# A change to a kernel

A Trainium2 kernel in raw Bass. Each change is traced through the code before it is run; then its result is given, and at the end why.

## The inputs

From the reference program:

~~~python
D_MODEL = 1024
BATCH = 1
SEQ = 256
DEPTH = 2
DEC_BATCH = 8
DEC_SEQ = 1
PAST_LEN = 1024
PAGE_SIZE = 128
N_A_LAYERS = DEPTH // 2
N_B_LAYERS = DEPTH - N_A_LAYERS
D_PLE = 256
D_FF = 2816
EPS = 1e-6
SSM_EXPAND = 2
D_INNER = SSM_EXPAND * D_MODEL
SSM_HEAD_DIM = 64
SSM_HEADS = D_INNER // SSM_HEAD_DIM
SSM_GROUPS = 8
HEADS_PER_GROUP = SSM_HEADS // SSM_GROUPS
D_STATE = 128
CONV_W = 4
CONV_DIM = D_INNER + 2 * SSM_GROUPS * D_STATE
SSD_CHUNK = 128
ATT_HEAD_DIM = 64
ATT_HEADS = D_MODEL // ATT_HEAD_DIM
ATT_KV_HEADS = 4
ATT_GROUP = ATT_HEADS // ATT_KV_HEADS
WINDOW = 128
Q_BLOCK = 128
ROPE_THETA = 10000.0
kernel_name = "yoco_mamba2_swa_sink_macaron_decoder_step"
F32 = jnp.float32
~~~

The reference program's inputs, by name, type and shape:

~~~text
x_prompt: float32 [1, 256, 1024]
x_sample: float32 [8, 1, 1024]
state_ssm: float32 [1, 8, 32, 64, 128]
state_conv: float32 [1, 8, 3, 4096]
cache_k: float32 [8, 128, 4, 64]
cache_v: float32 [8, 128, 4, 64]
p_prompt: float32 [2, 1, 256, 256]
p_sample: float32 [2, 8, 1, 256]
ffn1_norm: float32 [2, 1024]
ffn1_wi: float32 [2, 1024, 5632]
ffn1_wo: float32 [2, 2816, 1024]
mix_norm: float32 [2, 1024]
ffn2_norm: float32 [2, 1024]
ffn2_wi: float32 [2, 1024, 5632]
ffn2_wo: float32 [2, 2816, 1024]
ple_norm: float32 [2, 1024]
ple_gate: float32 [2, 1024, 1024]
ple_proj: float32 [2, 256, 1024]
ssm_in: float32 [1, 1024, 6176]
ssm_conv_w: float32 [1, 4, 4096]
ssm_conv_b: float32 [1, 4096]
ssm_dt_bias: float32 [1, 32]
ssm_a_log: float32 [1, 32]
ssm_d: float32 [1, 32]
ssm_norm: float32 [1, 2048]
ssm_out: float32 [1, 2048, 1024]
kv_norm: float32 [1024]
w_kv: float32 [1024, 512]
k_norm: float32 [64]
w_q: float32 [1, 1024, 1024]
q_norm: float32 [1, 64]
attn_sinks: float32 [1, 16]
w_o: float32 [1, 1024, 1024]
~~~

## The kernel

This version passes the check below. Parts that the changes do not touch are left out, as marked.

~~~python
from contextlib import ExitStack
import numpy as np
import concourse.bass as bass
from concourse import mybir
F32 = mybir.dt.float32
F32R = mybir.dt.float32r
ACT = mybir.ActivationFunctionType
ALU = mybir.AluOpType
AX = mybir.AxisListType
P = 128
D = 1024
KT = D // P
T = 256
SEQS = 8
N = T + SEQS
FT = 2816 // P
EPS = 1e-6
HEADS = 32
XT = 16
# ... lines 20 to 22 left out
AH = 16
RING = 4
UNIT = KT * P
SCALE = 64 ** -0.5
# ... lines 27 to 41 left out
HREADY = {"f1o0": 0, "sout": FT, "f2o0": FT + XT, "f1o1": 2 * FT + XT, "o": 3 * FT + XT, "f2o1": 3 * FT + XT + 8}
C_ID, C_TRI, C_ONE, C_BLK, C_ROT, C_COS, C_SIN, C_MASK = 0, 128, 256, 384, 512, 640, 640 + N, 640 + 2 * N
# ... lines 44 to 46 left out
V_CW, V_CB, V_D, V_NG, V_ALOG, V_DTB, V_KN, V_QN, V_SINKD, V_SINK = 72, 200, 232, 248, 264, 265, 266, 267, 268, 269
NV = 269 + AH
# ... lines 49 to 55 left out
def trunk_kernel(nc, weights, xT, pT, cst, vec, convst, ssm0, kcT, vc_in, ck, cv,
                 y_out, ssm_p, conv_p, kv_p, ssm_s, conv_s, k_old, v_old, kv_new):
    dtx_rows = nc.dram_tensor("dtx_rows", (SEQS, XT * P), F32, kind="Internal").ap()
    with ExitStack() as ctx:
        def sb(name, shape, dt=F32):
            return ctx.enter_context(nc.sbuf_tensor(name, shape, dt))
        def sem(name):
            return ctx.enter_context(nc.semaphore(name))
# ... lines 64 to 72 left out
        hh = sb("hh", [P, FT, N], F32R)
        hl = sb("hl", [P, FT, N], F32R)
# ... lines 75 to 77 left out
        zs = sb("zs", [P, XT, N])
# ... lines 79 to 83 left out
        vs = sb("vs", [P, NV])
        avec = sb("avec", [P, 1])
        gsq = sb("gsq", [P, 2, N])
        small = sb("small", [P, 1024])
        bank = [ctx.enter_context(nc.psum_tensor(f"bank{b}", [P, 512], F32)) for b in range(8)]
        ident, tri, ones = cs[:, C_ID:C_ID + P], cs[:, C_TRI:C_TRI + P], cs[:, C_ONE:C_ONE + P]
        blk, rot = cs[:, C_BLK:C_BLK + P], cs[:, C_ROT:C_ROT + P]
        cosT, sinT, mask = cs[:, C_COS:C_COS + N], cs[:, C_SIN:C_SIN + N], cs[:, C_MASK:C_MASK + 384]
# ... lines 92 to 107 left out
        hh_ready = sem("hh_ready")
        hl_ready = sem("hl_ready")
# ... lines 110 to 116 left out
        dve_step = sem("dve_step")
# ... lines 118 to 169 left out
        roped = sem("roped")
        v_tr = sem("v_tr")
        v_tok = sem("v_tok")
        cache_in = sem("cache_in")
        old_out = sem("old_out")
        kv_out = sem("kv_out")
        dec_p = sem("dec_p")
        dec_d = sem("dec_d")
        dec_a = sem("dec_a")
        dec_a_go = sem("dec_a_go")
        s_done = sem("s_done")
        s_max = sem("s_max")
        s_exp = sem("s_exp")
# ... lines 183 to 190 stand in the diff
        dtT = [small[:, o_ + 32 * c:o_ + 32 * c + 32] for c in range(2)]
        o_ += 64
        da4 = [small[:, o_ + P * c:o_ + P * c + P] for c in range(2)]
        tok = sb("tok", [P, 2, 3, HEADS])
        da_bc = sb("da_bc", [P, SEQS, HEADS])
        da_d = sb("da_d", [P, XT, SEQS])
        dt_d = sb("dt_d", [P, XT, SEQS])
# ... lines 198 to 205 left out
        zf = zs[:, :, :].rearrange("p k n -> p (k n)")
# ... lines 207 to 209 left out
        csum = xact[:, :, T:N]
        hl_mid = hl[:, 10:16, :].rearrange("p k n -> p (k n)")
# ... lines 212 to 214 left out
        ident_r, mask_r = hl[:, 16, 0:P], hl[:, 16, P:2 * P]
        cum4 = hl[:, 17, 0:2 * P]
# ... lines 217 to 222 left out
        guf = gu[:, :, :].rearrange("p k n -> p (k n)")
        cbb = [guf[:, 256 * b:256 * b + 256] for b in range(2)]
        isc, h1 = guf[:, 512:768], guf[:, 768:1024]
        xraw = guf[:, 0:4 * 260].rearrange("p (k n) -> p k n", k=4)
        pj = xact[:, 0:8, :]
        qf, kf, vf = xact[:, 0:8, :], xact[:, 8:10, :], xact[:, 10:12, :]
        xf = xact[:, :, :].rearrange("p k n -> p (k n)")
# ... lines 230 to 240 stand in the diff
        def link(eng, step, count, ins):
            count[0] += 1
            ins.then_inc(step, 1)
            eng.wait_ge(step, count[0])
        @block.sync
        def _(sp):
            sp.dma_start(raw[:, 0, :], weights[0]).then_inc(raw_landed[0], 16)
            sp.dma_start(x[:, :, :], xT).then_inc(w_init, 16)
            sp.dma_start(vs[:, :], vec).then_inc(w_init, 16)
# ... lines 250 to 265 left out
        def _(pe):
            pe.sem_inc(unit_used, RING)
            def split_products(out, w, tile, rh, rl, start, stop):
                c = slice(tile * P, tile * P + P)
# ... lines 270 to 272 left out
            def unit_a(stage, i, j, b_wait=None, x_wait=False, rh=xh, rl=xl, kv_wait=False, banks=4):
# ... lines 274 to 279 left out
                for k in range(KT):
# ... lines 281 to 284 left out
                    mm = split_products(out[:, 0:N], s, k, rh[:, k, :], rl[:, k, :], k == 0, k == KT - 1)
                mm.then_inc(unit_used, 1)
            def sums(stage, b_wait=None):
# ... lines 288 to 292 left out
                for k in range(KT):
                    mm = pe.matmul(bank[4][:, 0:N], ones, sq3[:, k, :], start=k == 0, stop=k == KT - 1)
                mm.then_inc(sums_done, 1)
# ... lines 296 to 305 left out
            def head_sum_(n_):
                pe.wait_ge(head_sq, n_ + 1)
                if n_ > 0:
                    pe.wait_ge(head_var, n_)
                pe.matmul(bank[5][:, 0:N], blk, aw[:, n_ % 2, :], start=True, stop=True).then_inc(head_sum, 1)
            def head_rot(n_, tile):
                pe.wait_ge(head_n, n_ + 1)
                if n_ > 0:
                    pe.wait_ge(roped, n_)
# ... lines 315 to 318 left out
                    for j in range(RING):
                        unit_a(stage, i, j, **ops)
            def unit_b(stage, u, s, kt, where, order, first, hready):
                pe.wait_ge(lo_ready, u + 1)
                pe.wait_ge(hl_ready, hready)
                rh, rl = (hh[:, kt, :], hl[:, kt, :]) if isinstance(kt, int) else (
                    hh[:, bass.ds(kt, 1), :].rearrange("p a n -> p (a n)"), hl[:, bass.ds(kt, 1), :].rearrange("p a n -> p (a n)"))
# ... lines 326 to 331 stand in the diff
                h0_ = HREADY[stage]
                u, _, s = unit(U0[stage], 0, 0)
                unit_b(stage, u, s, 0, after, (4, 5, 6, 7, 0, 1, 2, 3), True, h0_ + 1)
                loops = (n - 3) // RING
                with pe.Fori(0, loops) as i:
                    for j in range(1, RING + 1):
                        u, _, s = unit(U0[stage], i, j)
# ... lines 339 to 343 left out
                pe.wait_ge(hl_ready, h0_ + n)
                for m in range(KT):
                    for j in (n - 2, n - 1):
                        mm = split_products(bank[m][:, 0:N], (U0[stage] + j) % RING, m, hh[:, j, :], hl[:, j, :], False, j == n - 1)
                    if m < KT - 1:
                        mm.then_inc(b_done, 1)
                mm.then_inc(unit_used, 2)
            def embed(stage, layer):
                pe.wait_ge(pl_ready, layer + 1)
                for j in range(2):
                    u, _, s = unit(U0[stage], 0, j)
                    pe.wait_ge(lo_ready, u + 1)
                    for m in range(4):
                        a = A0[stage] + 4 * j + m
                        pe.wait_ge(a_free, a + 1)
                        for k in range(2):
                            mm = split_products(bank[a % 4][:, 0:N], s, 2 * m + k, ph[:, k, :], pl[:, k, :], k == 0, k == 1)
                        mm.then_inc(unit_used if m == 3 else pj_done, 1)
            def chunk_in(k):
                g, c = k // 2, k % 2
                r = slice(128 * c, 128 * c + 128)
# ... lines 365 to 367 left out
                pe.transpose(bank[4][:, 128:256], xact[:, 16 + g, r], ident)
                pe.transpose(bank[4][:, 256:384], xact[:, 2 * g, r], ident)
                pe.transpose(bank[4][:, 384:512], xact[:, 2 * g + 1, r], ident).then_inc(ssd_in, 1)
# ... lines 371 to 374 left out
                pe.matmul(bank[5][:, 0:512], ident_r, mask_r.unsqueeze(1).to_broadcast([P, 4, P]), start=False, stop=True).then_inc(ssd_diff, 1)
            def chunk_out(k):
# ... lines 377 to 389 left out
                mm = pe.matmul(bank[3][:, 0:256], cbb[k % 2][:, 128:256], xte[k % 2], start=True, stop=True)
                if c == 1:
                    mm = pe.matmul(bank[3][:, 256:512], xact[:, 24 + g, 128:256], h1, start=True, stop=True)
                mm.then_inc(ssd_part, 1)
            def add_inter(g):
                pe.wait_ge(ssd_isc, g + 1)
                for n_ in range(2):
                    mm = pe.matmul(bank[6 + g % 2][:, 256 * n_ + 128:256 * n_ + 256], isc[:, 128 * n_:128 * n_ + 128], ident,
                                   start=False, stop=True, skip_group_check=True)
                mm.then_inc(ssd_tr, 1)
            def decode_state(q):
                pe.wait_ge(h0_landed[q % 4], 16 * (q // 4 + 1))
                for j in range(XT):
                    mm = pe.matmul(bank[2][:, 8 * j + q:8 * j + q + 1], h0buf[q % 4][:, 128 * j:128 * j + 128],
                                   c_d[:, j // 2, q:q + 1], start=True, stop=True)
                mm.then_inc(h0_used, 1)
            def norm_sums(g):
# ... lines 407 to 409 left out
                pe.matmul(bank[2][:, 0:N], ones, gsq[:, 0, :], start=True, stop=False)
                pe.matmul(bank[2][:, 0:N], ones, gsq[:, 1, :], start=False, stop=True).then_inc(gated_sum, 1)
# ... lines 412 to 420 left out
            pe.transpose(bank[4][:, 0:64], dd[:, 0:128], ident[0:64, 0:64])
            pe.transpose(bank[4][:, 64:128], dd[:, 128:256], ident[0:64, 0:64]).then_inc(pre_p, 1)
            z_unit(0)
            pe.wait_ge(pre_d, 1)
            for c in range(2):
                dta = da4[c][:, 0:HEADS]
                pe.matmul(bank[5][:, 64 * c:64 * c + 32], tri, dta, start=True, stop=True)
                pe.matmul(bank[5][:, 64 * c + 32:64 * c + 64], ones, dta, start=True, stop=True)
                mm = pe.matmul(bank[2][:, 128 * c:128 * c + 128], da4[c], tri, start=True, stop=True)
            mm.then_inc(pre_p, 1)
# ... lines 431 to 433 left out
            pe.matmul(bank[7][:, 0:256], ones[32:64, :], dgl[32:64], start=True, stop=True)
            pe.matmul(bank[6][:, 0:256], ones[0:32, :], dgl[0:32], start=True, stop=True)
            pe.matmul(bank[3][:, 0:64], ones, bc_d[:, :, :], start=True, stop=True).then_inc(pre_p, 1)
            pe.wait_ge(pre_d, 5)
            for s_ in range(2, SLOTS):
# ... lines 439 to 450 left out
                if s_ == SLOTS - 2:
                    pe.wait_ge(ssd_y, G)
                    for j in range(XT):
                        mm = pe.transpose(bank[3 + j // 4][0:SEQS, 128 * (j % 4):128 * (j % 4) + 128], dtx_d[:, j, :], ident)
                    mm.then_inc(dtx_tr, 1)
# ... lines 456 to 466 left out
            for t in range(KT + 3):
                if t < KT:
                    unit_a("q", 0, t, 3 if t < 4 else None, x_wait=(t == 0))
                if t == 0:
                    pe.wait_ge(b_free, 8 * 4)
                    for c in range(2):
                        for n_ in range(2):
                            mm = pe.transpose(bank[7][:, 256 * c + 128 * n_:256 * c + 128 * n_ + 128], vf[:, n_, 128 * c:128 * c + 128], ident)
                    mm.then_inc(v_tr, 1)
                if t == 1:
                    sums("q", 3)
                if t < KT + 2:
# ... lines 479 to 540 stand in the diff
            stage_b("f2o1", FT, "pg1")
            first_units_p("pg1", 5)
        @block.scalar
        def _(act):
            steps = [0]
            def round_unit(u, q, s):
                act.wait_ge(raw_landed[s], q * 16 + 16)
                act.wait_ge(unit_used, u + 1)
                act.activation(whi[:, s, :], raw[:, s, :], ACT.Copy).then_inc(hi_ready, 1)
# ... lines 550 to 560 left out
            def split_tile(m, gain, xh=xh):
                act.activation(xh[:, m, :], x[:, m, :], ACT.Copy, scale=vs[:, gain + m:gain + m + 1]).then_inc(xh_ready, 1)
# ... lines 563 to 573 left out
            def ffn_in(stage, out, ffn, aside=None):
# ... lines 575 to 577 left out
                def round_h(i, p):
                    act.wait_ge(h_ready, FT * ffn + 2 * i + p + 1)
                    dst = hh[:, p, :] if isinstance(i, int) else hh[:, bass.ds(2 * i + p, 1), :].rearrange("p a n -> p (a n)")
                    act.activation(dst, gu[:, 2 * p + 1, :], ACT.Copy).then_inc(hh_ready, 1)
# ... lines 582 to 613 left out
            def split_p(layer):
                act.wait_ge(p_landed, 16 * (layer + 1))
                act.activation(ph[:, :, :], gsq[:, :, :], ACT.Copy).then_inc(ph_ready, 1)
# ... lines 617 to 651 left out
            def conv_body(i, j0):
                for p in range(4):
                    ahead("sin", *((0, j0 + p) if isinstance(i, int) else (i - 1, j0 + p)))
                    first = isinstance(i, int) and p == 0
# ... lines 656 to 664 left out
            act.activation(xact[:, CT - 1, 0:T], xact[:, CT - 1, 0:T], ACT.Silu).then_inc(conv_act, 1)
# ... lines 666 to 669 left out
            act.activation(cum4, bank[2][:, 0:256], ACT.Copy).then_inc(pre_a, 1)
            act.wait_ge(pre_d, 4)
            act.activation(tok[:, :, :, :], tok[:, :, :, :], ACT.Exp).then_inc(pre_a, 1)
            ahead("sin", 0, 34)
            def select(k):
# ... lines 675 to 677 left out
                act.activation(diffLg[k % 2], diffL[c].bitcast(F32), ACT.Copy, scale=cs[:, C_SEL + g:C_SEL + g + 1]).then_inc(ssd_sel, 1)
# ... lines 679 to 681 left out
            act.activation(da_d[:, :, :], da_d[:, :, :], ACT.Exp)
            act.activation(da_bc[:, :, :], da_bc[:, :, :], ACT.Exp).then_inc(pre_a, 1)
            def zsilu(t0):
                act.wait_ge(a_free, A0["sin"] + 33 + t0 + 8 + 4)
                act.activation(zs[:, t0:t0 + 8, :], zs[:, t0:t0 + 8, :], ACT.Silu).then_inc(z_silu, 1)
            for s_ in range(2, SLOTS):
# ... lines 688 to 694 left out
                if 0 <= k < 2 * G:
# ... lines 696 to 700 left out
                    act.activation(Dm[k % 2], bank[5][:, 0:512], ACT.Exp).then_inc(ssd_exp, 1)
                if s_ in NORM_AT:
# ... lines 703 to 706 left out
                    act.activation(gsq[:, :, :], zs[:, 2 * g:2 * g + 2, :], ACT.Square).then_inc(gated_sq, 1)
                    if g % 4 == 3:
                        act.wait_ge(gated_var, g + 1)
                        v_ = xact[:, 2 * g - 6:2 * g + 1:2, :]
                        act.activation(v_, v_, ACT.Sqrt).then_inc(gated_std, 1)
                        for t in range(2 * g - 6, 2 * g + 2):
                            act.wait_ge(gn_ready, t + 1)
                            act.activation(hh[:, t, :], zs[:, t, :], ACT.Copy).then_inc(hh_ready, 1)
# ... lines 715 to 725 left out
            def kv_high():
                for m in range(KT):
                    act.activation(xh[:, m, :], x[:, m, :], ACT.Copy, scale=vs[:, G_KV + m:G_KV + m + 1]).then_inc(kvh_ready, 1)
            ffn_in("f1i1", "f1o1", 2, kv_high)
            for j in range(4):
                ahead("kv", 0, j)
            ahead_all("f1o1", FT)
            split_x(G_MIX + 8, 3, "f1o1", FT)
            for t in range(KT + 2):
                head_square(t, kf[:, t, :] if t < 2 else qf[:, t - 2, :], A0["kv"] + t if t < 2 else A0["q"] + t - 2)
                if t < KT:
                    ahead("q", 0, t)
# ... lines 738 to 755 stand in the diff
            ffn_in("f2i1", "f2o1", 3, lambda: split_p(1))
            ahead("pp1", 0, 0)
            ahead("pp1", 0, 1)
            ahead_all("f2o1", FT)
            split_x(G_PLE + 8, 5, "f2o1", FT)
            gates("pg1", 1, None)
        @block.vector
        def _(dve):
            steps = [0]
            def low_unit(u, q, s):
                dve.wait_ge(hi_ready, u + 1)
                dve.tensor_tensor(wlo[:, s, :], raw[:, s, :], whi[:, s, :].bitcast(F32), ALU.subtract).then_inc(lo_ready, 1)
# ... lines 768 to 778 left out
            def low_x(m, gain, n_, xh=xh, xl=xl):
                dve.wait_ge(xh_ready, n_ + m + 1)
                dve.scalar_tensor_tensor(out=xl[:, m, :], in0=x[:, m, :], scalar=vs[:, gain + m:gain + m + 1],
                                         in1=xh[:, m, :].bitcast(F32), op0=ALU.mult, op1=ALU.subtract).then_inc(xl_ready, 1)
            def add_b(stage, n, scale, gain, after):
                b = BSTAGE[stage]
                for m in range(KT):
# ... lines 786 to 789 left out
                    dve.scalar_tensor_tensor(out=x[:, m, :], in0=bank[m][:, 0:N], scalar=scale, in1=x[:, m, :],
                                             op0=ALU.mult, op1=ALU.add).then_inc(b_free, 1)
# ... lines 792 to 796 left out
            def row_factor(stage):
                dve.wait_ge(sums_done, NORM[stage] + 1)
                dve.tensor_scalar(rstd[:, :], bank[4][:, 0:N], 1.0 / D, EPS, ALU.mult, ALU.add).then_inc(var_ready, 1)
                dve.wait_ge(std_ready, NORM[stage] + 1)
                link(dve, dve_step, steps, dve.reciprocal(rstd[:, :], rstd[:, :]))
            def take(dst, stage, j, i=0, cols=slice(0, N), signal=True, banks=4):
                dve.wait_ge(unit_used, U0[stage] + j + 4 * i + 1 + RING)
                ins = dve.tensor_tensor(dst, bank[(A0[stage] + j) % banks][:, cols], rstd[:, cols], ALU.mult)
                return ins.then_inc(a_free, 1) if signal else ins
            def ffn_in(stage, out, ffn, aside=None):
# ... lines 807 to 814 left out
                def low_h(i, p):
                    dve.wait_ge(hh_ready, HREADY[out] + 2 * i + p + 1)
                    one = (lambda a: a[:, p, :]) if isinstance(i, int) else (lambda a: a[:, bass.ds(2 * i + p, 1), :].rearrange("p a n -> p (a n)"))
                    dve.tensor_tensor(one(hl), gu[:, 2 * p + 1, :], one(hh).bitcast(F32), ALU.subtract).then_inc(hl_ready, 1)
# ... lines 819 to 961 left out
            for c in range(2):
                dve.tensor_copy(dtT[c], bank[4][:, 64 * c + 32:64 * c + 64])
                ins = dve.tensor_copy(da4[c].rearrange("p (k h) -> p k h", k=4), bank[4][:, 64 * c:64 * c + 32].unsqueeze(1).to_broadcast([P, 4, HEADS]))
            ins.then_inc(pre_d, 1)
            for k in (0, 32):
                ins = dve.tensor_tensor(dgl[k:k + 32], ident[k:k + 32, k:k + 32].unsqueeze(1).to_broadcast([32, SEQS, HEADS]),
# ... lines 968 to 972 left out
            for k in range(3):
                link(dve, dve_step, steps, dve.tensor_tensor(cwork, convs[:, :, k, :], cw_(k), ALU.mult))
                ins = dve.tensor_tensor(csum, csum, cwork, ALU.add)
# ... lines 976 to 997 left out
            for k in (32, 96):
                ins = dve.tensor_tensor(cum4[k:k + 32], bank[2][k:k + 32, 0:256], cum4[k:k + 32].bitcast(F32), ALU.subtract)
            link(dve, dve_step, steps, ins)
            for c in range(2):
# ... lines 1002 to 1007 left out
                ins = dve.tensor_scalar(diffL[c][64:128], cum_[64:128], -1.0, None, ALU.mult)
# ... lines 1009 to 1013 left out
            for b in range(2):
                hs = slice(64 * b, 64 * b + 64)
                spread = lambda ps: ps[hs, 0:256].rearrange("p (s k b) -> p b k s", s=SEQS, b=2)[:, b]
                dve.tensor_copy(da_d[hs, :, :], spread(bank[6]))
                ins = dve.tensor_copy(dt_d[hs, :, :], spread(bank[7]))
# ... lines 1019 to 1063 left out
            def finish(g):
                dve.wait_ge(ssd_tr, g + 1)
                for n_ in range(2):
                    xt_ = xact[:, 2 * g + n_, 0:T]
                    ins = dve.scalar_tensor_tensor(out=xt_, in0=xt_, scalar=vs[:, V_D + 2 * g + n_:V_D + 2 * g + n_ + 1],
                                                   in1=bank[6 + g % 2][:, 256 * n_:256 * n_ + 256], op0=ALU.mult, op1=ALU.add)
                ins.then_inc(ssd_y, 1)
            def low_z(t):
                dve.wait_ge(hh_ready, HREADY["sout"] + t + 1)
                dve.tensor_tensor(hl[:, t, :], zs[:, t, :], hh[:, t, :].bitcast(F32), ALU.subtract).then_inc(hl_ready, 1)
            for s_ in range(2, SLOTS):
# ... lines 1075 to 1077 left out
                if s_ in NORM_AT:
# ... lines 1079 to 1081 left out
                    dve.tensor_tensor(zs[:, 2 * g:2 * g + 2, :], zs[:, 2 * g:2 * g + 2, :], xact[:, 2 * g:2 * g + 2, :], ALU.mult).then_inc(gated, 1)
# ... lines 1083 to 1091 left out
                if s_ in NORM_AT:
                    dve.wait_ge(gated_sum, g + 1)
                    dve.tensor_scalar(xact[:, 2 * g, :], bank[2][:, 0:N], 1.0 / 256, EPS, ALU.mult, ALU.add).then_inc(gated_var, 1)
                    if g % 4 == 3:
                        dve.wait_ge(gated_std, g // 4 + 1)
                        v_ = xact[:, 2 * g - 6:2 * g + 1:2, :]
                        link(dve, dve_step, steps, dve.reciprocal(v_, v_))
                        for t in range(2 * g - 6, 2 * g + 2):
                            dve.scalar_tensor_tensor(out=zs[:, t, :], in0=zs[:, t, :], scalar=vs[:, V_NG + t:V_NG + t + 1],
# ... lines 1101 to 1104 left out
                if s_ == SLOTS - 2:
                    dve.wait_ge(dtx_tr, 1)
                    for n_ in range(4):
                        ins = dve.tensor_copy(dtxt[:, 512 * n_:512 * n_ + 512], bank[3 + n_][0:SEQS, :])
                    ins.then_inc(dtx_row, 1)
# ... lines 1110 to 1117 left out
            for j in range(4):
                take((kf if j < 2 else vf)[:, j % 2, :], "kv", j)
# ... lines 1120 to 1122 left out
            for t in range(KT + 3):
                if t == 1:
                    head_norm(1, kf[:, 1, :], V_KN)
                    rope(0, kf[:, 0, :])
                    ahead("q", 0, 1)
                    row_factor("q")
                    take(qf[:, 0, :], "q", 0)
                    take(qf[:, 1, :], "q", 1)
                    dve.wait_ge(v_tr, 1)
                    dve.tensor_copy(vtok, bank[7][:, :].rearrange("p (c n) -> p c n", c=2)).then_inc(v_tok, 1)
                    continue
                if 2 <= t < KT:
                    take(qf[:, t, :], "q", t)
                if t < KT + 2:
                    head_norm(t, kf[:, 0, :] if t == 0 else qf[:, t - 2, :], V_KN if t == 0 else V_QN)
                if t > 1:
# ... lines 1139 to 1200 stand in the diff
            embed("pp1", 1)
            ahead_all("f2o1", FT)
            add_b("f2o1", FT, 0.5, G_PLE + 8, "pg1")
            gates("pg1", 1, None)
        @block.gpsimd
        def _(pool):
            steps = [0]
# ... lines 1208 to 1228 left out
            for q in range(SEQS):
# ... lines 1230 to 1232 left out
                pool.dma_start(lateB, dtx_rows[q:q + 1, :].to_broadcast([P, XT * P])).then_inc(late_in[1], 16)
                pool.wait_ge(late_in[0], 16 * (q + 1))
                pool.tensor_tensor(lateA.rearrange("p (h w) -> p h w", h=HEADS), lateA.rearrange("p (h w) -> p h w", h=HEADS),
                                   da_bc[:, q, :].unsqueeze(2).to_broadcast([P, HEADS, 64]), ALU.mult)
                pool.wait_ge(late_in[1], 16 * (q + 1))
                link(pool, pool_step, steps, pool.tensor_tensor(lateB.rearrange("p (g w) -> p g w", g=G), lateB.rearrange("p (g w) -> p g w", g=G),
                                                                b_d[:, :, q].unsqueeze(2).to_broadcast([P, G, 256]), ALU.mult))
                link(pool, pool_step, steps, pool.tensor_tensor(lateA, lateA, lateB, ALU.add))
# ... lines 1241 to 1243 left out
            pool.dma_start(kc, kcT).then_inc(cache_in, 16)
            pool.dma_start(vc, vc_in).then_inc(cache_in, 16)
            pool.wait_ge(roped, 2)
            pool.wait_ge(v_tok, 1)
            pool.dma_start(kv_p[0], kf[:, :, 128:256]).then_inc(kv_out, 16)
            pool.dma_start(kv_p[1], vf[:, :, 128:256]).then_inc(kv_out, 16)
            pool.dma_start(kv_new[0], kf[:, :, T:N]).then_inc(kv_out, 16)
            pool.dma_start(kv_new[1], vf[:, :, T:N]).then_inc(kv_out, 16)
# ... lines 1252 to 1265 left out
def columns(v):
    return v.reshape(-1, P).T
# ... lines 1268 to 1287 left out
def kernel(**inputs):
# ... lines 1289 to 1327 left out
    ins = {k: nc.dram_tensor(k, v_.shape, mybir.dt.from_np(v_.dtype), kind="ExternalInput").ap() for k, v_ in arrays.items()}
# ... lines 1329 to 1346 left out
~~~

## The check

Each version is built for the chip and then run in the instruction-level simulator with its race detector on. The run must end, and the outputs must be finite and agree with the reference within bounds. A version can fail by a data race, a semaphore race, a deadlock, NaN or inf, wrong values, a read of memory that it has not written, or a refusal by the build. The simulator fills memory that was never written with NaN and refuses most reads of bytes that still belong to an earlier tile. The race detector takes semaphore waits and drains, with what follows from them, as order. Queue order serves between TensorE's matmuls and transposes, except in the row-tile case below; on another engine it does not order a compute instruction's write after an earlier compute instruction's read, whatever the distance. It also counts as data races, when nothing orders them, two engines on one PSUM bank and 32-partition quadrant, reads included; two matmuls from different row tiles of one tiling mode into one bank and quadrant; and two Pool instructions in which different Q7 cores both read or both write the same 16 partitions, the cores being counted from each operand's start partition. A wait on an engine's compute instruction covers its earlier compute instructions. Most reads of SBUF or PSUM bytes last written under another tensor's name are refused, padding included.

## Change 1, to the kernel above

~~~diff
--- before.py
+++ after.py
@@ -183,8 +183,8 @@
         s_prob = sem("s_prob")
         p_tr = sem("p_tr")
         p_read = sem("p_read")
+        dec_o = sem("dec_o")
         pv_done = sem("pv_done")
-        o_read = sem("o_read")
         block = ctx.enter_context(nc.Block())
         dd = small[0:64, 0:N]
         o_ = N
@@ -230,11 +230,13 @@
         vtok = xf[:, 12 * N:12 * N + 512].rearrange("p (c n) -> p c n", c=2)
         kc = xf[:, 14 * N:14 * N + 2048].rearrange("p (k s w) -> p k s w", k=2, s=SEQS)
         vc = xf[:, 22 * N:22 * N + 2048].rearrange("p (s n) -> p s n", s=SEQS)
-        o32 = zs[:, 0:8, :]
-        sm = zs[:, 8:11, :].rearrange("p k n -> p (k n)")[:, 0:768].rearrange("p (b n) -> p b n", b=2)
-        pT_ = zs[:, 11:14, :].rearrange("p k n -> p (k n)")[:, 0:768].rearrange("p (b n) -> p b n", b=2)
+        o32 = zs[:, 0, 0:KT * SEQS].rearrange("p (k s) -> p k s", k=KT)
+        zb = zs[:, 8:16, :].rearrange("p k n -> p (k n)")
+        sm = [zb[:, 384 * b:384 * b + 384] for b in range(3)]
+        pT_ = [zb[:, 1152 + 384 * b:1536 + 384 * b] for b in range(2)]
         aw = gu
-        mx = small[:, 0:4]; nmx = small[:, 4:8]; rs = small[:, 8:12]; es = small[:, 12:16]; rr = small[:, 16:20]
+        mx, nmx, rs, es, rr = ([small[:, 6 * n_ + 2 * b:6 * n_ + 2 * b + 2] for b in range(3)] for n_ in range(5))
+        nsink = small[:, 30:30 + AH]
         dS = small[:, 128:128 + 129]; dP = small[:, 260:260 + 129]; sTd = small[:, 400:528]
         prod = small[:, 528:656]; dgP = small[:, 656:784]; pTd = small[:, 784:912]; od = small[:, 912:976]
         dm = small[:, 976:984]
@@ -326,6 +328,8 @@
                 for m in order:
                     if first and m == 0:
                         pe.wait_ge(a_free, A0[where] + 4)
+                    if first and m == 2 and stage == "o":
+                        pe.wait_ge(hl_ready, HREADY[stage] + KT)
                     mm = split_products(bank[m][:, 0:N], s, m, rh, rl, first, False)
                 mm.then_inc(unit_used, 1)
             def stage_b(stage, n, after):
@@ -479,62 +483,73 @@
                     head_sum_(t)
                 if t > 0:
                     head_rot(t - 1, kf[:, t - 1, :] if t < 3 else qf[:, t - 3, :])
-            pe.wait_ge(roped, 10)
-            pe.wait_ge(cache_in, 32)
-            for b in range(2):
-                hs = slice(64 * b, 64 * b + 64)
-                for q in range(SEQS):
-                    for kp in range(2):
-                        c_ = 8 * q + 4 * kp
-                        mm = pe.matmul(bank[4 + b][:, c_:c_ + 4], kc[hs, kp, q, :], qf[hs, 4 * kp:4 * kp + 4, T + q],
-                                       start=True, stop=True)
-            mm.then_inc(dec_p, 1)
-            pe.wait_ge(dec_d, 2)
-            pe.transpose(bank[6][:, 0:128], sTd, ident)
-            pe.matmul(bank[6][0:64, 128:129], prod[0:64, 0:64], ones[0:64, 0:1], start=True, stop=True)
-            pe.matmul(bank[7][64:128, 0:1], prod[64:128, 0:64], ones[64:128, 0:1], start=True, stop=True).then_inc(dec_p, 1)
-            pe.wait_ge(dec_d, 3)
-            pe.transpose(bank[6][:, 0:128], dP[:, 0:128], ident)
-            pe.matmul(bank[5][:, 0:128], ones, dgP, start=True, stop=True).then_inc(dec_p, 1)
-            pe.wait_ge(dec_d, 4)
-            for q in range(SEQS):
-                for kp in range(2):
+            def decode_step(n_):
+                if n_ == 0:
+                    pe.wait_ge(roped, 10)
+                    pe.wait_ge(cache_in, 32)
                     for b in range(2):
-                        c_ = 8 * q + 4 * kp
-                        mm = pe.matmul(bank[4][64 * b:64 * b + 64, c_:c_ + 4], vc[:, q, 64 * (2 * kp + b):64 * (2 * kp + b) + 64],
-                                       pTd[:, 64 * b + c_:64 * b + c_ + 4], start=True, stop=True)
-            mm.then_inc(dec_p, 1)
+                        hs = slice(64 * b, 64 * b + 64)
+                        for q in range(SEQS):
+                            for kp in range(2):
+                                c_ = 8 * q + 4 * kp
+                                mm = pe.matmul(bank[b][:, c_:c_ + 4], kc[hs, kp, q, :], qf[hs, 4 * kp:4 * kp + 4, T + q],
+                                               start=True, stop=True)
+                elif n_ == 1:
+                    pe.wait_ge(dec_d, 2)
+                    pe.transpose(bank[0][:, 128:256], sTd, ident)
+                    pe.matmul(bank[0][0:64, 256:257], prod[0:64, 0:64], ones[0:64, 0:1], start=True, stop=True)
+                    mm = pe.matmul(bank[1][64:128, 256:257], prod[64:128, 0:64], ones[64:128, 0:1], start=True, stop=True)
+                elif n_ == 2:
+                    pe.wait_ge(dec_d, 3)
+                    pe.transpose(bank[0][:, 128:256], dP[:, 0:128], ident)
+                    mm = pe.matmul(bank[1][:, 128:256], ones, dgP, start=True, stop=True)
+                else:
+                    pe.wait_ge(dec_d, 4)
+                    for q in range(SEQS):
+                        for kp in range(2):
+                            for b in range(2):
+                                c_ = 8 * q + 4 * kp
+                                mm = pe.matmul(bank[0][64 * b:64 * b + 64, c_:c_ + 4], vc[:, q, 64 * (2 * kp + b):64 * (2 * kp + b) + 64],
+                                               pTd[:, 64 * b + c_:64 * b + c_ + 4], start=True, stop=True)
+                mm.then_inc(dec_p, 1)
             def scores(e):
                 t, b = e // 2, e % 2
                 hs = slice(64 * b, 64 * b + 64)
-                if e < 2:
-                    pe.wait_ge(dec_d, 5)
-                else:
+                if e == 0:
+                    pe.wait_ge(roped, KT + 2)
+                if e >= 2:
                     pe.wait_ge(s_max, e - 1)
                 k = kf[hs, t // 4, :]
                 pe.matmul(bank[4 + b][:, 0:128], qf[hs, t, 0:128], k[:, 0:128], start=True, stop=True)
                 pe.matmul(bank[4 + b][:, 128:384], qf[hs, t, 128:256], k[:, 0:256], start=True, stop=True).then_inc(s_done, 1)
-            scores(0)
-            scores(1)
+            def transposes(e):
+                pe.wait_ge(s_prob, e + 1)
+                if e >= 2:
+                    pe.wait_ge(p_read, e - 1)
+                for n_ in range(3):
+                    mm = pe.transpose(bank[6 + e % 2][:, 128 * n_:128 * n_ + 128], sm[e % 3][:, 128 * n_:128 * n_ + 128], ident)
+                mm.then_inc(p_tr, 1)
+            def weighted_sum(e):
+                t, b = e // 2, e % 2
+                pe.wait_ge(p_read, e + 1)
+                if t >= 2 and b == 0:
+                    pe.wait_ge(hl_ready, HREADY["o"] + t - 1)
+                ob = bank[2 + t % 2][64 * b:64 * b + 64, :]
+                v_ = slice(64 * (2 * (t // 4) + b), 64 * (2 * (t // 4) + b) + 64)
+                pe.matmul(ob[:, 0:128], vtok[:, 0, v_], pT_[e % 2][:, 0:128], start=True, stop=True)
+                pe.matmul(ob[:, 128:256], vtok[:, 0, v_], pT_[e % 2][:, 128:256], start=True, stop=False)
+                pe.matmul(ob[:, 128:256], vtok[:, 1, v_], pT_[e % 2][:, 256:384], start=False, stop=True).then_inc(pv_done, 1)
             pe.wait_ge(v_tok, 1)
-            for e in range(AH):
-                t, b = e // 2, e % 2
-                pe.wait_ge(s_prob, e + 1)
-                if e > 0:
-                    pe.wait_ge(p_read, e)
-                for n_ in range(3):
-                    mm = pe.transpose(bank[6][:, 128 * n_:128 * n_ + 128], sm[:, b, 128 * n_:128 * n_ + 128], ident)
-                mm.then_inc(p_tr, 1)
-                if e + 2 < AH:
-                    scores(e + 2)
-                pe.wait_ge(p_read, e + 1)
-                if e > 0:
-                    pe.wait_ge(o_read, e)
-                ob = bank[7][64 * b:64 * b + 64, :]
-                v_ = slice(64 * (2 * (t // 4) + b), 64 * (2 * (t // 4) + b) + 64)
-                pe.matmul(ob[:, 0:128], vtok[:, 0, v_], pT_[:, b, 0:128], start=True, stop=True)
-                pe.matmul(ob[:, 128:256], vtok[:, 0, v_], pT_[:, b, 128:256], start=True, stop=False)
-                pe.matmul(ob[:, 128:256], vtok[:, 1, v_], pT_[:, b, 256:384], start=False, stop=True).then_inc(pv_done, 1)
+            for e in range(AH + 3):
+                if e < AH:
+                    scores(e)
+                if 0 <= e - 2 < AH:
+                    transposes(e - 2)
+                if 0 <= e - 3:
+                    weighted_sum(e - 3)
+                if e < 4:
+                    decode_step(e)
+            pe.wait_ge(dec_d, 5)
             stage_b("o", 8, "f2i1")
             ffn_in("f2i1", 4)
             embed("pp1", 1)
@@ -738,18 +753,26 @@
                 head_root(t)
                 if t == 1:
                     root("q")
-            act.wait_ge(dec_a_go, 1)
-            act.activation(dP, dS, ACT.Exp, bias=dm[:, 1:2], accum_out=dm[:, 2:3])
-            act.activation(dm[:, 3:4], dm[:, 1:2], ACT.Exp, bias=vs[:, V_SINKD:V_SINKD + 1]).then_inc(dec_a, 1)
-            for e in range(AH):
-                b = e % 2
-                act.wait_ge(s_max, e + 1)
-                act.activation(sm[:, b, 0:128], sm[:, b, 0:128], ACT.Exp, bias=nmx[:, 2 * b:2 * b + 1], accum_out=rs[:, 2 * b:2 * b + 1])
-                act.activation(sm[:, b, 128:384], sm[:, b, 128:384], ACT.Exp, bias=nmx[:, 2 * b + 1:2 * b + 2], accum_out=rs[:, 2 * b + 1:2 * b + 2])
-                act.activation(es[:, 2 * b:2 * b + 2], nmx[:, 2 * b:2 * b + 2], ACT.Exp, bias=vs[:, V_SINK + e:V_SINK + e + 1]).then_inc(s_exp, 1)
-            for t in range(KT):
-                act.wait_ge(o_read, 2 * t + 2)
-                act.activation(hh[:, t, :], o32[:, t, :], ACT.Copy).then_inc(hh_ready, 1)
+            def decode_exp():
+                act.wait_ge(dec_a_go, 1)
+                act.activation(dP, dS, ACT.Exp, bias=dm[:, 1:2], accum_out=dm[:, 2:3])
+                act.activation(dm[:, 3:4], dm[:, 1:2], ACT.Exp, bias=vs[:, V_SINKD:V_SINKD + 1]).then_inc(dec_a, 1)
+            for e in range(AH + 4):
+                if e == 2:
+                    decode_exp()
+                if e < AH:
+                    b = e % 3
+                    act.wait_ge(s_max, e + 1)
+                    act.activation(sm[b][:, 0:128], sm[b][:, 0:128], ACT.Exp, bias=nmx[b][:, 0:1], accum_out=rs[b][:, 0:1])
+                    act.activation(sm[b][:, 128:384], sm[b][:, 128:384], ACT.Exp, bias=nmx[b][:, 1:2], accum_out=rs[b][:, 1:2])
+                    act.activation(es[b], nmx[b], ACT.Exp, bias=vs[:, V_SINK + e:V_SINK + e + 1]).then_inc(s_exp, 1)
+                if e == 5:
+                    act.wait_ge(dec_d, 5)
+                    act.activation(hh[:, 0:KT, T:N], o32, ACT.Copy).then_inc(dec_o, 1)
+                if e >= 5 and e % 2 == 1:
+                    t = (e - 5) // 2
+                    act.wait_ge(pv_done, 2 * t + 2)
+                    act.activation(hh[:, t, 0:T], bank[2 + t % 2][:, 0:T], ACT.Copy).then_inc(hh_ready, 1)
             ahead_all("o", 8)
             split_x(G_F2 + 8, 4, "o", 8)
             act.dma_start(gsq[:, :, :], pT[1]).then_inc(p_landed, 16)
@@ -1139,62 +1162,80 @@
                     rope(t - 1, kf[:, 1, :] if t == 2 else qf[:, t - 3, :])
                 if t < KT:
                     ahead("q", 0, t)
-            dve.wait_ge(dec_p, 1)
-            dve.wait_ge(roped, 10)
-            dve.tensor_copy(sTd[:, 0:64], bank[4][:, 0:64])
-            dve.tensor_copy(sTd[:, 64:128], bank[5][:, 0:64]).then_inc(dec_d, 1)
-            dve.tensor_tensor(prod.rearrange("p (a b) -> p a b", a=2)[:, 0, :].rearrange("p (s k i) -> p s k i", s=SEQS, k=2),
-                              qf[:, :, T:N].rearrange("p (k i) s -> p s k i", k=2),
-                              kf[:, :, T:N].rearrange("p k s -> p s k").unsqueeze(3).to_broadcast([P, SEQS, 2, 4]), ALU.mult).then_inc(dec_d, 1)
-            dve.wait_ge(dec_p, 2)
-            dve.tensor_scalar(dS[:, 0:128], bank[6][:, 0:128], SCALE, None, ALU.mult)
-            dve.tensor_scalar(dS[0:64, 128:129], bank[6][0:64, 128:129], SCALE, None, ALU.mult)
-            link(dve, dve_step, steps, dve.tensor_scalar(dS[64:128, 128:129], bank[7][64:128, 0:1], SCALE, None, ALU.mult))
-            link(dve, dve_step, steps, dve.tensor_reduce(dm[:, 0:1], dS, AX.X, ALU.max))
-            link(dve, dve_step, steps, dve.tensor_scalar(dm[:, 0:1], dm[:, 0:1], vs[:, V_SINKD:V_SINKD + 1], None, ALU.max))
-            dve.tensor_scalar(dm[:, 1:2], dm[:, 0:1], -1.0, None, ALU.mult).then_inc(dec_a_go, 1)
-            dve.wait_ge(dec_a, 1)
-            link(dve, dve_step, steps, dve.tensor_tensor(dm[:, 4:5], dm[:, 2:3], dm[:, 3:4], ALU.add))
-            link(dve, dve_step, steps, dve.reciprocal(dm[:, 4:5], dm[:, 4:5]))
-            link(dve, dve_step, steps, dve.tensor_scalar(dP, dP, dm[:, 4:5], None, ALU.mult))
-            dve.tensor_scalar(dgP, ident, dP[:, 128:129], None, ALU.mult).then_inc(dec_d, 1)
-            dve.wait_ge(dec_p, 3)
-            dve.tensor_copy(pTd, bank[6][:, 0:128]).then_inc(dec_d, 1)
-            dve.wait_ge(dec_p, 4)
-            for b in range(2):
-                hs = slice(64 * b, 64 * b + 64)
-                od3 = od[hs, :].rearrange("p (s k i) -> p s k i", s=SEQS, k=2)
-                link(dve, dve_step, steps, dve.tensor_tensor(od3, bank[5][hs, 64 * b:64 * b + 64].rearrange("p (s k i) -> p s k i", s=SEQS, k=2),
-                                                             vf[hs, :, T:N].rearrange("p k s -> p s k").unsqueeze(3).to_broadcast([64, SEQS, 2, 4]), ALU.mult))
-                ins = dve.tensor_tensor(o32[hs, :, T:N].rearrange("p (k i) s -> p s k i", k=2), od3,
-                                        bank[4][hs, 0:64].rearrange("p (s k i) -> p s k i", s=SEQS, k=2), ALU.add)
-            ins.then_inc(dec_d, 1)
+            def decode_step(n_):
+                dve.wait_ge(dec_p, n_)
+                if n_ == 1:
+                    dve.tensor_copy(sTd[:, 0:64], bank[0][:, 0:64])
+                    dve.tensor_copy(sTd[:, 64:128], bank[1][:, 0:64]).then_inc(dec_d, 1)
+                    dve.tensor_tensor(prod.rearrange("p (a b) -> p a b", a=2)[:, 0, :].rearrange("p (s k i) -> p s k i", s=SEQS, k=2),
+                                      qf[:, :, T:N].rearrange("p (k i) s -> p s k i", k=2),
+                                      kf[:, :, T:N].rearrange("p k s -> p s k").unsqueeze(3).to_broadcast([P, SEQS, 2, 4]), ALU.mult).then_inc(dec_d, 1)
+                elif n_ == 2:
+                    dve.tensor_scalar(dS[:, 0:128], bank[0][:, 128:256], SCALE, None, ALU.mult)
+                    dve.tensor_scalar(dS[0:64, 128:129], bank[0][0:64, 256:257], SCALE, None, ALU.mult)
+                    link(dve, dve_step, steps, dve.tensor_scalar(dS[64:128, 128:129], bank[1][64:128, 256:257], SCALE, None, ALU.mult))
+                    link(dve, dve_step, steps, dve.tensor_reduce(dm[:, 0:1], dS, AX.X, ALU.max))
+                    link(dve, dve_step, steps, dve.tensor_scalar(dm[:, 0:1], dm[:, 0:1], vs[:, V_SINKD:V_SINKD + 1], None, ALU.max))
+                    dve.tensor_scalar(dm[:, 1:2], dm[:, 0:1], -1.0, None, ALU.mult).then_inc(dec_a_go, 1)
+                elif n_ == 3:
+                    dve.tensor_copy(pTd, bank[0][:, 128:256]).then_inc(dec_d, 1)
+                else:
+                    for b in range(2):
+                        hs = slice(64 * b, 64 * b + 64)
+                        od3 = od[hs, :].rearrange("p (s k i) -> p s k i", s=SEQS, k=2)
+                        link(dve, dve_step, steps, dve.tensor_tensor(od3, bank[1][hs, 128 + 64 * b:192 + 64 * b].rearrange("p (s k i) -> p s k i", s=SEQS, k=2),
+                                                                     vf[hs, :, T:N].rearrange("p k s -> p s k").unsqueeze(3).to_broadcast([64, SEQS, 2, 4]), ALU.mult))
+                        ins = dve.tensor_tensor(o32[hs].rearrange("p (k i) s -> p s k i", k=2), od3,
+                                                bank[0][hs, 0:64].rearrange("p (s k i) -> p s k i", s=SEQS, k=2), ALU.add)
+                    ins.then_inc(dec_d, 1)
+            def decode_prob():
+                dve.wait_ge(dec_a, 1)
+                link(dve, dve_step, steps, dve.tensor_tensor(dm[:, 4:5], dm[:, 2:3], dm[:, 3:4], ALU.add))
+                link(dve, dve_step, steps, dve.reciprocal(dm[:, 4:5], dm[:, 4:5]))
+                link(dve, dve_step, steps, dve.tensor_scalar(dP, dP, dm[:, 4:5], None, ALU.mult))
+                dve.tensor_scalar(dgP, ident, dP[:, 128:129], None, ALU.mult).then_inc(dec_d, 1)
             def maxima(e):
-                b = e % 2
+                b = e % 3
                 dve.wait_ge(s_done, e + 1)
-                link(dve, dve_step, steps, dve.scalar_tensor_tensor(out=sm[:, b, :], in0=bank[4 + b][:, 0:384], scalar=SCALE, in1=mask, op0=ALU.mult, op1=ALU.add))
-                dve.tensor_reduce(mx[:, 2 * b:2 * b + 1], sm[:, b, 0:128], AX.X, ALU.max)
-                link(dve, dve_step, steps, dve.tensor_reduce(mx[:, 2 * b + 1:2 * b + 2], sm[:, b, 128:384], AX.X, ALU.max))
-                link(dve, dve_step, steps, dve.tensor_scalar(mx[:, 2 * b:2 * b + 2], mx[:, 2 * b:2 * b + 2], vs[:, V_SINK + e:V_SINK + e + 1], None, ALU.max))
-                dve.tensor_scalar(nmx[:, 2 * b:2 * b + 2], mx[:, 2 * b:2 * b + 2], -1.0, None, ALU.mult).then_inc(s_max, 1)
-            maxima(0)
-            for e in range(AH):
-                t, b = e // 2, e % 2
-                hs = slice(64 * b, 64 * b + 64)
-                if e + 1 < AH:
-                    maxima(e + 1)
+                if e >= 3:
+                    dve.wait_ge(p_tr, e - 2)
+                link(dve, dve_step, steps, dve.scalar_tensor_tensor(out=sm[b], in0=bank[4 + e % 2][:, 0:384], scalar=SCALE, in1=mask, op0=ALU.mult, op1=ALU.add))
+                dve.tensor_reduce(mx[b][:, 0:1], sm[b][:, 0:128], AX.X, ALU.max)
+                link(dve, dve_step, steps, dve.tensor_reduce(mx[b][:, 1:2], sm[b][:, 128:384], AX.X, ALU.max))
+                dve.tensor_scalar(nmx[b], mx[b], -1.0, nsink[:, e:e + 1], ALU.mult, ALU.min).then_inc(s_max, 1)
+            def probabilities(e):
+                b = e % 3
                 dve.wait_ge(s_exp, e + 1)
-                link(dve, dve_step, steps, dve.tensor_tensor(rr[:, 2 * b:2 * b + 2], rs[:, 2 * b:2 * b + 2], es[:, 2 * b:2 * b + 2], ALU.add))
-                link(dve, dve_step, steps, dve.reciprocal(rr[:, 2 * b:2 * b + 2], rr[:, 2 * b:2 * b + 2]))
-                dve.tensor_scalar(sm[:, b, 0:128], sm[:, b, 0:128], rr[:, 2 * b:2 * b + 1], None, ALU.mult)
-                dve.tensor_scalar(sm[:, b, 128:384], sm[:, b, 128:384], rr[:, 2 * b + 1:2 * b + 2], None, ALU.mult).then_inc(s_prob, 1)
+                link(dve, dve_step, steps, dve.tensor_tensor(rr[b], rs[b], es[b], ALU.add))
+                link(dve, dve_step, steps, dve.reciprocal(rr[b], rr[b]))
+                dve.tensor_scalar(sm[b][:, 0:128], sm[b][:, 0:128], rr[b][:, 0:1], None, ALU.mult)
+                dve.tensor_scalar(sm[b][:, 128:384], sm[b][:, 128:384], rr[b][:, 1:2], None, ALU.mult).then_inc(s_prob, 1)
+            def read_transposed(e):
                 dve.wait_ge(p_tr, e + 1)
-                dve.tensor_copy(pT_[:, b, :], bank[6][:, 0:384]).then_inc(p_read, 1)
-                dve.wait_ge(pv_done, e + 1)
-                dve.tensor_copy(o32[hs, t, 0:T], bank[7][hs, 0:T]).then_inc(o_read, 1)
-            for t in range(KT):
-                dve.wait_ge(hh_ready, HREADY["o"] + t + 1)
-                dve.tensor_tensor(hl[:, t, :], o32[:, t, :], hh[:, t, :].bitcast(F32), ALU.subtract).then_inc(hl_ready, 1)
+                if e >= 2:
+                    dve.wait_ge(pv_done, e - 1)
+                dve.tensor_copy(pT_[e % 2], bank[6 + e % 2][:, 0:384]).then_inc(p_read, 1)
+            link(dve, dve_step, steps, dve.tensor_scalar(nsink, vs[:, V_SINK:V_SINK + AH], -1.0, None, ALU.mult))
+            for e in range(AH + 4):
+                if e < AH:
+                    maxima(e)
+                if 0 <= e - 1 < AH:
+                    probabilities(e - 1)
+                if 0 <= e - 2 < AH:
+                    read_transposed(e - 2)
+                if e < 2:
+                    decode_step(e + 1)
+                if e == 2:
+                    decode_prob()
+                if e in (3, 4):
+                    decode_step(e)
+                if e == 5:
+                    dve.wait_ge(dec_o, 1)
+                    dve.tensor_tensor(hl[:, 0:KT, T:N], o32, hh[:, 0:KT, T:N].bitcast(F32), ALU.subtract)
+                if e >= 5 and e % 2 == 1:
+                    t = (e - 5) // 2
+                    dve.wait_ge(hh_ready, HREADY["o"] + t + 1)
+                    dve.tensor_tensor(hl[:, t, 0:T], bank[2 + t % 2][:, 0:T], hh[:, t, 0:T].bitcast(F32), ALU.subtract).then_inc(hl_ready, 1)
             ahead_all("o", 8)
             add_b("o", 8, 1.0, G_F2 + 8, "f2i1")
             ffn_in("f2i1", "f2o1", 3, lambda: low_p(1))
~~~

### Trace

1. The hunks, in order.
 - Semaphores: `dec_o` added, `o_read` removed.
 - Views: `o32` shrinks to `zs[:, 0, 0:64]`. `sm` becomes three 384-column slots and `pT_` two, all in `zs` tiles 8 to 15. `mx, nmx, rs, es, rr` become three two-column slots each in `small[:, 0:30]`, and `nsink` is `small[:, 30:46]`.
 - `unit_b`: a `hl_ready` wait before bank 2 for stage "o".
 - PE: decode moves to banks 0 and 1 in four steps inside the head pipeline. Scores use banks 4/5, transposes 6/7, weighted sums 2/3.
 - ACT: `decode_exp` at trip 2, the decode `hh` columns at trip 5, prefill `hh` read from PSUM.
 - DVE: four helpers plus decode steps; `hl` computed from PSUM.

2. View sizes. `zb` has 8*264 = 2112 columns. `sm` ends at 1152 and `pT_[1]` at 1920, so both fit without overlap. `small` slots end at 6*4+4+2 = 30, `nsink` at 46, and `dS` starts at 128. `o32` is in tile 0, apart from `zb`. All are disjoint.

3. Does the maximum keep its meaning? The new line is `dve.tensor_scalar(nmx[b], mx[b], -1.0, nsink[:, e:e + 1], ALU.mult, ALU.min)`. It gives min(-mx, -sink) = -max(mx, sink), as before. The second scalar is a [P,1] operand and the first an immediate. `nsink` is written for all 16 columns under a `link` before the loop. Values agree.

4. Three-slot reuse at e = 3, slot 0. `maxima(3)` waits `p_tr` >= 1, posted by `transposes(0)`, which waited `s_prob` >= 1. That follows `probabilities(0)`, which waited `s_exp` >= 1. The PE read of `sm[0]`, the ACT reads of `nmx[0]`, and the DVE reads of `mx[0]`, `rr[0]`, `rs[0]` and `es[0]` therefore all lie behind a semaphore. ACT rewrites `rs[0]` only after `s_max` >= 4, posted after `probabilities(0)`. At e = 15 the wait is `p_tr` >= 13, that is head 12, the previous user of slot 0. Closed.

5. Banks 4 to 7. `scores(2)` rewrites bank 4 after `s_max` >= 1, and the linked read in `maxima(0)` precedes that increment. `transposes(2)` rewrites bank 6 after `p_read` >= 1. `pT_[0]` is rewritten by `read_transposed(2)` after `pv_done` >= 1. For first use, `roped` >= 10 follows the DVE work on head norms, and `v_tok` >= 1 frees bank 7. Scores from rows 0-63 always target bank 4 and those from rows 64-127 bank 5, so row tiles do not mix in a bank.

6. Banks 2 and 3. For t = 2, `weighted_sum(4)` waits `hl_ready` >= HREADY["o"]+1, posted by the DVE subtract for t = 0, which waited on ACT's `hh_ready`. Both readers are finished, and ordered against each other. For t = 7 the wait is +6, which is t = 5 on the same bank. Heads 2t and 2t+1 write partitions 0-63 and 64-127, and ACT waits `pv_done` >= 2t+2. In `unit_b` the order reaches m = 2 only after `hl_ready` +8, so the last readers are gone. Closed.

7. Decode banks 0 and 1. `dec_d` >= 2 follows both `sTd` copies. `dec_d` >= 3 follows the `dS` reads. `dec_d` >= 4 follows the `pTd` copy. Step 3 then overwrites columns 0-63 of bank 0, and bank 1 columns 128-255 survive for `bank[1][hs, 128 + 64 * b:192 + 64 * b]`. `pe.wait_ge(dec_d, 5)` guards `stage_b`. The two 64-row `prod` products go to different banks. The q takes from banks 0-3 precede `roped` 10. Closed.

8. Could the four engine streams block each other?
 - Trip 0: PE posts `s_done` 1 and `dec_p` 1. DVE posts `s_max` 1 and `dec_d` 2.
 - Trip 1: PE decode posts `dec_p` 2. DVE posts `s_prob` 1, then `dec_a_go`.
 - Trip 2: ACT runs `decode_exp` before head 2. PE posts `p_tr` 1 before waiting for `dec_d` 3. DVE reads it, then `decode_prob` posts 3.
 - Trip 3: PE needs `dec_d` 4, and DVE needs `s_done` 4, `p_tr` 2 and `dec_p` 3, all posted before PE waits.
 - Trip 4: `dec_p` 4 leads to `dec_d` 5.
 - Trip 5: ACT gets `dec_d` 5 and posts `dec_o`. `pv_done` 2 came from PE trip 4.
 - Trip 7: `weighted_sum(4)` needs `hl_ready` +1, posted on DVE trip 5.
 - Last trips: PE ends at e = 18 with head 15. ACT and DVE finish t = 7 at e = 19 with `pv_done` 16.
 No cycle appears.

9. Decode columns of `hh` and `hl`. ACT writes `hh[:, 0:KT, T:N]` after `dec_d` 5. DVE subtracts after `dec_o`. That subtract carries no increment, but the `hl_ready` increment that follows on DVE covers it by the check's own rule. The prefill writes touch only 0:T, so all 264 columns are written before "o". ACT and DVE may both read PSUM in fp32. The `hh_ready` and `hl_ready` totals remain eight.

10. Which order did the removed waits supply? Formerly `scores(0)` stood behind `dec_d` 5 and so behind `cache_in`. Now `sm[0]`, flat `zs` columns 2112-2495, can be written after `roped` 10 alone. `decode_step(1)` on DVE waits `dec_p` 1, so later slots still follow `cache_in`. Does Pool still use `zs` then, through `lateA` or `lateB`? The loop over those buffers precedes the cache DMAs on Pool, but their definitions are left out. The printed lines show no Pool access to `zs`. The last of the earlier `zs` readers that are printed, `low_z` and the ACT copies, finished behind `hh_ready` and `hl_ready` long before. This place stays open rather than faulty.

11. `qf`, `kf` and `vtok` are ready under `roped` 10 and `v_tok`. The cache operands keep their own `cache_in` wait in step 0. No `o_read` use remains in the changed blocks.

12. Every printed chain closes. The riskiest new access is the earlier write to `sm[0]`, ordered only by `s_done` 1. An alias of the late buffers in `zs` would make it a race, but nothing printed establishes one. For the PSUM outputs the closing line is `pe.wait_ge(hl_ready, HREADY["o"] + t - 1)`. The forecast is a pass, with the left-out views as the main doubt.

Verdict before the run: it passes the check (chance of passing: 66 in 100).

### Result

The version passed the check.

## Why change 1 passed

A near version failed with a data race:

~~~text
PsumBankConflict: PSUM bank conflict (core 0): PE WRITE(bank2) and the earlier DVE READ(bank2) both use PSUM bank 2, partitions 0-31, and nothing orders them: the earlier instruction is DVE instruction #1371 and engine PE is only synchronized with DVE instructions through #1370.
Prior Instruction I-8835 : DVE TensorTensor wait:S[hh_ready]>=89 out=[dt.float32r@hl_set+1584:[[5808, 128], [1, 256]]] in=[dt.float32@bank2_set:[[512, 128], [1, 256]], dt.float32@hh_set+1584:[[5808, 128], [1, 256]]] op=AluOpType.subtract  update:S[hl_ready]++1
[cut]
~~~

From that version to this one:

~~~diff
--- before.py
+++ after.py
@@ -329,4 +329,6 @@
                     if first and m == 0:
                         pe.wait_ge(a_free, A0[where] + 4)
+                    if first and m == 2 and stage == "o":
+                        pe.wait_ge(hl_ready, HREADY[stage] + KT)
                     mm = split_products(bank[m][:, 0:N], s, m, rh, rl, first, False)
                 mm.then_inc(unit_used, 1)
~~~

The most exposed place is the hand-over of banks 2 and 3 to `stage_b("o", 8, "f2i1")`. The change makes DVE read PSUM late: `hl[:, t, 0:T]` is now computed from `bank[2 + t % 2]`. Inside the attention loop, PE's last wait on these readers is in `weighted_sum(14)`: t = 7 waits for `HREADY["o"] + 6`, which covers only t = 0 to 5. The `unit_b` entry asks for just `h0_ + 1`. The reads for t = 6 (bank 2) and t = 7 (bank 3) are left.

The line that holds them is `pe.wait_ge(hl_ready, HREADY[stage] + KT)`, placed before m = 2. The order (4,5,6,7,0,1,2,3) puts banks 2 and 3 last, so one wait covers both.

The near version lacks only that wait. Its message names the DVE read of bank 2 under `hh_ready`>=89. `HREADY["o"]` is 3*22+16 = 82, so 89 = 82 + t + 1 gives t = 6, exactly the uncovered read. The PE writer is not identified in the uncut message; it is likely the first "o" product into bank 2.

The rule is the check's, and the PSUM page of the Trainium skill agrees: two engines on one bank and quadrant at once collide, so a semaphore must order them.

On a chip. No chip run of this version is shown, and a pass in the simulator leaves that open.

The trace in hindsight. Step 6 decided it: its "`unit_b` the order reaches m = 2 only after `hl_ready` +8" is the wait that the near version lacks, and its t = 7 wait of +6 recounts correctly. Step 12 gives as its closing PSUM line the wait in `weighted_sum`, which alone would leave t = 6 and 7 open; step 6 had supplied the other. Step 10 rested on left-out definitions of `lateA` and `lateB`; the pass settles that the simulator found no race or refusal there, not how the views lie.

To carry over. When a change makes an engine read PSUM directly where it read an SBUF copy, find the last reads of each bank in the loop and check that the next stage's first write to that bank waits for them.
